# A change to a kernel

A Trainium2 kernel in Tile. Each change is traced through the code before it is run; then its result is given, and at the end why.

## The inputs

From the reference program:

~~~python
D_MODEL = 1024
BATCH = 1
SEQ = 512
DEPTH = 1
HEAD_DIM = 64
D_MIX = D_MODEL
D_MIX_A = D_MIX // 2
D_MIX_B = D_MIX - D_MIX_A
N_HEADS_A = D_MIX_A // HEAD_DIM
DIFF_QK_DIM = HEAD_DIM // 2
N_HEADS_B = D_MIX_B // HEAD_DIM
GQA_GROUP = 4
N_KV_B = N_HEADS_B // GQA_GROUP
D_FF = ((8 * D_MODEL // 3 + 127) // 128) * 128
GRID_W = 64
ROPE_THETA = 10000.0
ROPE_AXIS_DIM = HEAD_DIM // 2
N_BUCKETS = 32
MAX_DISTANCE = 128
Q_BLOCK = 128
EPS = 1e-6
COLS_QA = N_HEADS_A * 2 * DIFF_QK_DIM
COLS_KA = N_HEADS_A * 2 * DIFF_QK_DIM
COLS_VA = N_HEADS_A * HEAD_DIM
COLS_QB = N_HEADS_B * HEAD_DIM
COLS_KB = N_KV_B * HEAD_DIM
COLS_VB = N_KV_B * HEAD_DIM
D_IN_PROJ = COLS_QA + COLS_KA + COLS_VA + COLS_QB + COLS_KB + COLS_VB
kernel_name = "hybrid_diffattn_gqa_axialrope_macaron"
_first_inputs = setup_inputs
_narrow_inputs = setup_inputs
~~~

The reference program's inputs, by name, type and shape:

~~~text
x: float32 [1, 512, 1024]
ffn1_norm: float32 [1, 1024]
ffn1_w_gate: float32 [1, 1024, 2816]
ffn1_w_up: float32 [1, 1024, 2816]
ffn1_w_down: float32 [1, 2816, 1024]
mix_norm: float32 [1, 1024]
w_in: float32 [1, 1024, 2304]
lambda_q1: float32 [1, 32]
lambda_k1: float32 [1, 32]
lambda_q2: float32 [1, 32]
lambda_k2: float32 [1, 32]
diff_subln: float32 [1, 64]
q_norm: float32 [1, 64]
k_norm: float32 [1, 64]
rel_bias: float32 [32, 8]
w_out: float32 [1, 1024, 1024]
ffn2_norm: float32 [1, 1024]
ffn2_w_gate: float32 [1, 1024, 2816]
ffn2_w_up: float32 [1, 1024, 2816]
ffn2_w_down: float32 [1, 2816, 1024]
final_norm: float32 [1024]
~~~

## The kernel

This version passes the check below.

~~~python
from contextlib import ExitStack
import numpy as np
import concourse.bacc as bacc
import concourse.bass as bass
import concourse.tile as tile
from concourse import mybir
from concourse.bass_utils import run_bass_kernel_spmd
from concourse.masks import make_identity
F32 = mybir.dt.float32
F32R = mybir.dt.float32r
AF = mybir.ActivationFunctionType
ALU = mybir.AluOpType
AX = mybir.AxisListType
P = 128
S = 512
D = 1024
DFF = 2816
NK = D // P
NF = DFF // P
NT = S // P
EPS = 1e-6
BIG = 3.0e38
WARM = 10
KEEP = 3
JOIN = "VDD"
FILL_ORDER = ("qk1", "qk2", "va1", "qk3", "kv", "qb0", "qb1")
BANKS = {"A": 2, "B": 3, "C": 1, "D": 2}
O_TAGS = ("D", "DDBB")
AHEAD = 200
AHEAD_OF_A = 16.0
FILLS = (2.75, 2.75, 2.75, 2.75, 1.0, 1.0, 1.0, 1.0, 2.0)
LAG_T = 3
LAG_V = 4
NJ = NF // 2
NXG = 14
NAMES = [
    "x", "ffn1_norm", "ffn1_w_gate", "ffn1_w_up", "ffn1_w_down", "mix_norm", "w_in",
    "lambda_q1", "lambda_k1", "lambda_q2", "lambda_k2", "diff_subln", "q_norm", "k_norm",
    "rel_bias", "w_out", "ffn2_norm", "ffn2_w_gate", "ffn2_w_up", "ffn2_w_down", "final_norm",
]
def bucket_onehot():
    rel = np.arange(-511, 513)
    n = np.abs(rel)
    nf = np.maximum(n, 1).astype(np.float32)
    large = 8 + (np.log(nf / np.float32(8)) / np.float32(np.log(16.0)) * np.float32(8)).astype(np.int32)
    large = np.minimum(large, 15)
    b = np.where(rel > 0, 16, 0) + np.where(n < 8, n, large)
    return -(np.arange(32)[:, None] == b[None, :]).astype(np.float32)
def rope_tables():
    pos = np.arange(S)
    inv = np.float32(10000.0) ** (-np.arange(0, 32, 2, dtype=np.float32) / np.float32(32))
    row = (pos // 64).astype(np.float32)
    col = (pos % 64).astype(np.float32)
    ang = np.concatenate([row[:, None] * inv[None], col[:, None] * inv[None]], axis=-1)
    c = np.repeat(np.cos(ang), 2, axis=1)
    s = np.repeat(np.sin(ang), 2, axis=1)
    s[:, 0::2] *= np.float32(-1)
    return np.stack([c, s], axis=1).astype(np.float32)
class Blocks:
    def __init__(self, tc, pool, specs, ahead):
        self.tc, self.nc, self.pool, self.specs, self.ahead = tc, tc.nc, pool, specs, ahead
        self.raw, self.split = {}, {}
        self.nload = self.nsplit = 0
        self.fpool = None
    def load(self, upto):
        while self.nload < min(upto, len(self.specs)):
            i = self.nload
            name, kind, shape, parts = self.specs[i]
            t = self.pool.tile([P] + shape, F32, tag="raw", name=f"raw_{name}", bufs=2)
            for dst, src in parts:
                self.nc.sync.dma_start(out=t[dst], in_=src)
            self.raw[i] = t
            self.nload += 1
    def pair(self, shape, name):
        return [self.pool.tile([P] + shape, F32R, tag=w, name=f"{w}_{name}", bufs=2) for w in ("hi", "lo")]
    def parts(self, hi, lo, src):
        self.nc.scalar.copy(out=hi, in_=src)
        self.nc.vector.tensor_sub(lo, src, hi.bitcast(F32))
    def convert(self, upto):
        while self.nsplit < min(upto, len(self.specs)):
            i = self.nsplit
            self.load(i + 1)
            name, kind, shape, _ = self.specs[i]
            if kind == "gate_up" and self.fpool is None:
                return
            t = self.raw.pop(i)
            self.split[i] = getattr(self, kind)(t, shape, name)
            self.nsplit += 1
    def plain(self, t, shape, name):
        hi, lo = self.pair(shape, name)
        step = (shape[0] + 1) // 2
        for a in range(0, shape[0], step):
            b = min(shape[0], a + step)
            self.parts(hi[:, a:b, :], lo[:, a:b, :], t[:, a:b, :])
        return hi, lo
    def gate_up(self, t, shape, name):
        b11, b12, b21, b22 = t[:, 0:4, 0:P], t[:, 0:4, P:], t[:, 4:8, 0:P], t[:, 4:8, P:]
        hi, lo = self.pair(shape, name)
        T = {}
        for n, x, y in ((3, b22, b12), (1, b12, b11), (2, b22, b12), (4, b21, None)):
            if n != 1:
                T[n] = self.fpool.tile([P, 4, P], F32, tag="T", name=f"T{n}_{name}", bufs=3)
            eng = self.nc.gpsimd if n in (3, 2) else self.nc.vector
            eng.tensor_sub(b12 if n == 1 else T[n], x, T[2] if n == 4 else y)
        out = {1: (hi[:, 0:4, 0:P], lo[:, 0:4, 0:P]), 5: (hi[:, 0:4, P:], lo[:, 0:4, P:]),
               2: (hi[:, 4:8, 0:P], lo[:, 4:8, 0:P]), 3: (hi[:, 4:8, P:], lo[:, 4:8, P:])}
        self.parts(hi[:, 4:8, :], lo[:, 4:8, :], t[:, 4:8, :])
        self.parts(hi[:, 0:4, :], lo[:, 0:4, :], t[:, 0:4, :])
        for p, n in ((7, 3), (6, 2), (4, 4)):
            h, l = (self.fpool.tile([P, 4, P], F32R, tag=f"t{w}", name=f"t{w}{n}_{name}", bufs=4) for w in "hl")
            self.parts(h, l, T[n])
            out[p] = h, l
        return out
    def get(self, i, further=True):
        if not further:
            self.convert(i + 1)
            self.load(i + 2)
            return self.split.pop(i)
        with self.tc.high_priority(self.ahead):
            self.convert(i + 1)
            self.load(i + 2)
            self.convert(i + 2)
            self.load(i + 3)
        return self.split.pop(i)
def build(ctx, tc, a, out):
    nc = tc.nc
    PS = bass.MemoryType.PSUM
    x = a["x"][0]
    rows = lambda w, n: w.rearrange("(k p) c -> p k c", p=P)
    w_in = a["w_in"][0].rearrange("(k p) c -> p k c", p=P)
    w_out = a["w_out"][0].rearrange("(k p) c -> p k c", p=P)
    ffn = []
    for i in (1, 2):
        ffn.append([a[f"ffn{i}_w_{n}"][0].rearrange("(k p) c -> p k c", p=P) for n in ("gate", "up", "down")])
    const = ctx.enter_context(tc.tile_pool(name="const", bufs=1))
    keep = ctx.enter_context(tc.tile_pool(name="keep", bufs=1))
    wpool = ctx.enter_context(tc.tile_pool(name="wpool", bufs=2))
    xgpool = ctx.enter_context(tc.tile_pool(name="xgpool", bufs=1))
    psum = ctx.enter_context(tc.tile_pool(name="psum", bufs=1, space=PS))
    dram = ctx.enter_context(tc.tile_pool(name="dram", bufs=1, space=bass.MemoryType.DRAM))
    def bank(tag, name):
        return psum.tile([P, 512], F32, tag=tag, name=name, bufs=BANKS[tag])
    specs, at = [], {}
    def add(key, name, kind, shape, parts):
        at[key] = len(specs)
        specs.append((name, kind, shape, parts))
    full = slice(None)
    for i in (0, 1):
        g, u, d = ffn[i]
        for j in range(NJ):
            for m, w in (("g", g), ("u", u)):
                cs = slice(256 * j, 256 * j + 256)
                if (i, j) == (0, 0):
                    parts = [((full, slice(0, 4)), w[:, 0:4, cs]), ((full, slice(4, 8)), w[:, 4:8, cs])]
                else:
                    parts = [(full, w[:, :, cs])]
                add((m, i, j), f"{m}{i}{j}", "gate_up" if j else "plain", [NK, 256], parts)
        for j in range(NJ):
            add(("d", i, j), f"d{i}{j}", "plain", [2, D], [(full, d[:, 2 * j:2 * j + 2, :])])
        if i == 0:
            cols = {"va0": 1024, "va1": 1280, "kv": 2048, "qb0": 1536, "qb1": 1792}
            for nm in ("va0", "qk0") + FILL_ORDER:
                if nm in cols:
                    parts = [(full, w_in[:, :, cols[nm]:cols[nm] + 256])]
                else:
                    c = P * int(nm[2])
                    parts = [((full, full, slice(0, P)), w_in[:, :, c:c + P]),
                             ((full, full, slice(P, 2 * P)), w_in[:, :, 512 + c:512 + c + P])]
                add(nm, nm, "plain", [NK, 256], parts)
            for part in (0, 1):
                for h in (0, 1):
                    add(("o", part, h), f"o{part}{h}", "plain", [4, 512],
                        [(full, w_out[:, 4 * part:4 * part + 4, 512 * h:512 * h + 512])])
    blocks = Blocks(tc, wpool, specs, AHEAD)
    ordered = []
    def matmul(*args, **kw):
        i = nc.tensor.matmul(*args, **kw)
        if ordered:
            tc.keep_in_program_order(i)
    def transpose(*args):
        i = nc.tensor.transpose(*args)
        if ordered:
            tc.keep_in_program_order(i)
    def mm3(ps, lh, ll, rh, rl, start, stop):
        matmul(ps, lh, rh, start=start, stop=False)
        matmul(ps, lh, rl, start=False, stop=False)
        matmul(ps, ll, rh, start=False, stop=stop)
    ident = const.tile([P, P], F32, name="ident")
    make_identity(nc, ident)
    mhalf = const.tile([P, 16], F32, name="mhalf")
    nc.vector.memset(mhalf, -0.5)
    ffn_cm = tc.tile_pool(name="ffn1", bufs=1, reuse_waits="tile")
    fpool = blocks.fpool = ffn_cm.__enter__()
    warm = fpool.tile([P, S], F32R, tag="T", name="warm", bufs=3)
    nc.vector.memset(warm.bitcast(F32), 0.0)
    pw = bank("A", "warm_ps")
    for i in range(WARM):
        nc.tensor.matmul(pw, warm[:, :P], warm, start=True, stop=True)
    xv = x.rearrange("(t p) c -> p t c", p=P)
    xn = [keep.tile([P, D], F32, name=f"xn{t}") for t in range(NT)]
    def gain_rows(src):
        g = fpool.tile([P, D], F32, tag="ut", name="G", bufs=1)
        nc.sync.dma_start(out=g, in_=src.partition_broadcast(P))
        return g
    nc.sync.dma_start(out=xn[0], in_=xv[:, 0, :])
    nc.sync.dma_start(out=xn[1], in_=xv[:, 1, :])
    blocks.load(1)
    gcol = {}
    for nm in ("ffn1", "mix", "ffn2"):
        gcol[nm] = const.tile([P, NK], F32, name=f"gcol_{nm}")
        nc.sync.dma_start(out=gcol[nm], in_=a[f"{nm}_norm"][0].rearrange("(k p) -> p k", p=P))
        if nm == "ffn1":
            for t in (2, 3):
                nc.sync.dma_start(out=xn[t], in_=xv[:, t, :])
            blocks.load(2)
    def rsqrt(ss, tag):
        r = const.tile([P, 1], F32, tag="r", name=f"r_{tag}", bufs=4)
        total = ss
        if ss.shape[-1] == 2:
            nc.vector.tensor_add(r, ss[:, 0:1], ss[:, 1:2])
            total = r
        nc.vector.tensor_scalar(out=r, in0=total, scalar1=1.0 / D, scalar2=EPS, op0=ALU.mult, op1=ALU.add)
        last["pool"] = nc.gpsimd.tensor_tensor(out=r, in0=r, in1=mhalf[:, 0:1], op=ALU.pow).ins
        return r
    last = {}
    def after_last():
        stack_ = ExitStack()
        for e in ("act", "dve", "pool"):
            stack_.enter_context(tc.issue_after(last[e]))
        return stack_
    def root(t, tag, parts=2):
        z = fpool.tile([P, D], F32, tag="g1", name=f"z_{tag}{t}", bufs=2)
        ss = const.tile([P, 2], F32, tag="ss", name=f"ss_{tag}{t}", bufs=4)
        for h in range(parts):
            c = slice(D // parts * h, D // parts * (h + 1))
            nc.scalar.activation(z[:, c], xn[t][:, c], AF.Square, accum_out=ss[:, h:h + 1])
        return rsqrt(ss[:, :parts], f"{tag}{t}"), z
    def half_T(half, tags, tag, between=None, parts=2):
        ps = [bank(tags[kp], f"xt_{tag}{half}{kp}") for kp in range(4)]
        for i in range(2):
            t = 2 * half + i
            r, z = root(t, tag, parts)
            nc.vector.tensor_scalar_mul(z, xn[t], r)
            for k in range(NK):
                c = 256 * (k % 2) + P * i
                nc.tensor.transpose(ps[k // 2][:, c:c + P], z[:, P * k:P * k + P], ident)
            if between:
                between()
        return [(p.rearrange("p (k s) -> p k s", k=2)[:, e, :]) for p in ps for e in range(2)]
    def gained(hl, e, p, gain):
        last["act"] = nc.scalar.activation(hl[0][:, e, :], p, AF.Copy, scale=gain).ins
        last["dve"] = nc.vector.scalar_tensor_tensor(out=hl[1][:, e, :], in0=p, scalar=gain,
                                              in1=hl[0][:, e, :].bitcast(F32), op0=ALU.mult, op1=ALU.subtract).ins
    def pair_of(name):
        return [xgpool.tile([P, 4, 256], F32R, tag="xg", name=f"{name}{w}", bufs=NXG) for w in "hl"]
    def left_first(g, tag, between=None, parts=2):
        ps = half_T(0, "DDBB", tag, between, parts)
        L, raw = {}, {}
        for n in ("A11", "A12"):
            L[n] = pair_of(f"{n}{tag}")
            raw[n] = fpool.tile([P, 4, 256], F32, tag="H", name=f"{n}r{tag}", bufs=NJ)
        for k in range(NK):
            gained(L["A11" if k < 4 else "A12"], k % 4, ps[k], g[:, k:k + 1])
        for k in range(NK):
            nc.scalar.activation(raw["A11" if k < 4 else "A12"][:, k % 4, :], ps[k], AF.Copy, scale=g[:, k:k + 1])
        return L, raw
    def left_second(L, raw, g, tag, parts):
        ps = half_T(1, "BCDD", tag, None, parts)
        L["A21"] = [fpool.tile([P, 4, 256], F32R, tag="H", name=f"A21{w}{tag}", bufs=NJ) for w in "hl"]
        L["A22"] = pair_of(f"A22{tag}")
        for n in ("A21", "S1"):
            raw[n] = fpool.tile([P, 4, 256], F32, tag="H", name=f"{n}r{tag}", bufs=NJ)
        for k in range(NK):
            gained(L["A21" if k < 4 else "A22"], k % 4, ps[k], g[:, k:k + 1])
        for k in range(4):
            last["act"] = nc.scalar.activation(raw["A21"][:, k, :], ps[k], AF.Copy, scale=g[:, k:k + 1]).ins
            last["dve"] = nc.vector.scalar_tensor_tensor(
                out=raw["S1"][:, k, :], in0=ps[4 + k], scalar=g[:, 4 + k:5 + k],
                in1=raw["A21"][:, k, :], op0=ALU.mult, op1=ALU.add).ins
    def left_sums(L, raw, tag):
        for n, x_, y_ in (("S2", "S1", "A11"), ("S1", None, None), ("S3", "A11", "A21"), ("S4", "A12", "S2")):
            if x_:
                raw[n] = fpool.tile([P, 4, 256], F32, tag="H", name=f"{n}r{tag}", bufs=NJ)
                nc.vector.tensor_sub(raw[n], raw[x_], raw[y_])
            L[n] = pair_of(f"{n}{tag}")
            nc.scalar.copy(out=L[n][0], in_=raw[n])
            nc.vector.tensor_sub(L[n][1], raw[n], L[n][0].bitcast(F32))
    OPERAND = {1: "A11", 2: "A12", 3: "S4", 4: "A22", 5: "S1", 6: "S2", 7: "S3"}
    def gate_up(i, L, raw, second, other):
        H = []
        n = 0
        for j in range(NJ):
            Hj = fpool.tile([P, 4, 256], F32, tag="H", name=f"H{i}_{j}", bufs=NJ)
            g1 = fpool.tile([P, 4, 256], F32, tag="g1", name=f"g1_{i}_{j}", bufs=2)
            if j == 0:
                first_blocks(i, L, raw, Hj, g1, second)
            else:
                if other:
                    other(j)
                for m in "gu":
                    one_block(i, j, m, L, Hj, g1, n)
                    n += 1
            H.append(Hj)
        return H
    def first_blocks(i, L, raw, Hj, g1, second):
        ps = {(m, c): bank("A" if m == "g" else "B", f"{m}{i}_0{c}") for m in "gu" for c in range(2)}
        w = {}
        def products(m, r_):
            wh, wl = w[m]
            for c in range(2):
                o = ps[m, c][:, 256 * r_:256 * r_ + 256]
                cs = slice(P * c, P * c + P)
                for k in range(NK):
                    xh, xl = L[f"A{r_ + 1}{k // 4 + 1}"]
                    mm3(o, wh[:, k, cs], wl[:, k, cs], xh[:, k % 4, :], xl[:, k % 4, :],
                        start=k == 0, stop=k == NK - 1)
        w["g"] = blocks.get(at["g", i, 0], further=False)
        products("g", 0)
        with after_last():
            w["u"] = blocks.get(at["u", i, 0], further=False)
        second()
        products("u", 0)
        with after_last():
            left_sums(L, raw, f"f{i + 1}")
            blocks.convert(at["g", i, 1] + 1)
        for m in "gu":
            products(m, 1)
        for c in range(2):
            o = lambda m: ps[m, c].rearrange("p (r s) -> p r s", r=2)
            nc.scalar.activation(g1[:, c::2, :], o("g"), AF.Silu)
            nc.vector.scalar_tensor_tensor(out=Hj[:, c::2, :], in0=o("u"), scalar=0.5, in1=g1[:, c::2, :],
                                           op0=ALU.mult, op1=ALU.mult)
    def one_block(i, j, m, L, Hj, g1, n):
        w = blocks.get(at[(m, i, j)])
        nm = f"{m}{i}_{j}"
        acc = {}
        def product(p, c, half=0):
            if c not in acc:
                acc[c] = bank({"a": "A", "b": "B", "c": "CB"[n % 2], "d": "D"}[c], f"{c}{nm}")
            ps = acc[c][:, 256 * half:256 * half + 256]
            wh, wl = w[p]
            xh, xl = L[OPERAND[p]]
            for k in range(4):
                mm3(ps, wh[:, k, :], wl[:, k, :], xh[:, k, :], xl[:, k, :], start=k == 0, stop=k == 3)
            return acc[c].rearrange("p (u s) -> p u s", u=2)
        product(1, "a")
        p1 = fpool.tile([P, 1, 256], F32, tag="tmp", name=f"p1{nm}", bufs=2)
        nc.scalar.copy(out=p1[:, 0, :], in_=acc["a"][:, 0:256])
        product(2, "b")
        b_ = product(6, "b", 1)
        dst = g1 if m == "g" else fpool.tile([P, 4, 256], F32, tag="ut", name=f"ut{nm}", bufs=1)
        nc.vector.tensor_add(dst[:, 0::3, :], b_, p1.to_broadcast([P, 2, 256]))
        product(5, "c")
        c_ = product(7, "c", 1)
        nc.vector.tensor_add(dst[:, 1:3, :], c_, dst[:, 3:4, :].to_broadcast([P, 2, 256]))
        nc.vector.tensor_add(dst[:, 3, :], c_[:, 0, :], dst[:, 2, :])
        product(3, "d")
        d_ = product(4, "d", 1)
        nc.vector.tensor_add(dst[:, 1:3, :], d_, dst[:, 1:3, :])
        if m == "g":
            nc.scalar.activation(g1, g1, AF.Silu)
        else:
            nc.vector.scalar_tensor_tensor(out=Hj, in0=dst, scalar=0.5, in1=g1, op0=ALU.mult, op1=ALU.mult)
    LAST = 1
    def down(i, H, done):
        acc = {}
        for t, tags in ((2, "DD"), (3, "BB"), (0, "AA"), (1, "CB")):
            for h in range(2):
                acc[t, h] = bank(tags[h], f"dn{i}{t}{h}")
        ready = {}
        def left(j):
            if j < NJ and j not in ready:
                with tc.high_priority(AHEAD):
                    hl = pair_of(f"h{i}{j}")
                    nc.scalar.copy(out=hl[0], in_=H[j])
                    nc.vector.tensor_sub(hl[1], H[j], hl[0].bitcast(F32))
                    ready[j] = hl
        def products(js, w, t, halves=(0, 1)):
            for j in js:
                for c in range(2):
                    s = 2 * (t // 2) + c
                    hh, hl = (x_[:, s, P * (t % 2):P * (t % 2) + P] for x_ in ready[j])
                    for h in halves:
                        cs = slice(512 * h, 512 * h + 512)
                        mm3(acc[t, h], hh, hl, w[j][0][:, c, cs], w[j][1][:, c, cs],
                            start=j == 0 and c == 0, stop=j == NJ - 1 and c == 1)
        w = {}
        for j in range(NJ):
            left(j)
            w[j] = blocks.get(at["d", i, j])
            left(j + 1)
            if j < NJ - LAST:
                for t in range(NT):
                    products([j], w, t)
        for t in (2, 3, 0, 1):
            for h in range(2):
                products(range(NJ - LAST, NJ), w, t, (h,))
                cs = slice(512 * h, 512 * h + 512)
                nc.vector.tensor_add(xn[t][:, cs], acc[t, h], xn[t][:, cs])
            done(t)
    def temp(shape, name):
        return fpool.tile(shape, F32, tag="H", name=name, bufs=NJ)
    def temp_r(shape, name):
        return fpool.tile(shape, F32R, tag="H", name=name, bufs=NJ)
    toep = []
    tabs = {}
    subln = const.tile([P, 1], F32, name="subln")
    nlam = const.tile([P, 1], F32, name="nlam")
    def small_things(j):
        if j == 1:
            bias_inputs()
        if j == 3:
            bias_rows()
            other_tables()
    oh = []
    def bias_inputs():
        for j in range(2):
            nc.sync.dma_start(out=subln[64 * j:64 * j + 64, :], in_=a["diff_subln"].rearrange("o k -> k o"))
        nc.vector.tensor_scalar_mul(subln, subln, 0.8)
        relb = const.tile([32, 8], F32, name="relb")
        nc.sync.dma_start(out=relb, in_=a["rel_bias"])
        rbh = const.tile([32, 8], F32R, name="rbh")
        rbl = const.tile([32, 8], F32R, name="rbl")
        nc.vector.tensor_copy(rbh, relb)
        nc.vector.tensor_sub(rbl, relb, rbh.bitcast(F32))
        oh.append((rbh, rbl))
        for h in range(2):
            onehot = temp([32, 512], f"onehot{h}")
            nc.sync.dma_start(out=onehot, in_=a["c_onehot"][:, 512 * h:512 * h + 512])
            oh_r = temp_r([32, 512], f"onehot_r{h}")
            nc.vector.tensor_copy(oh_r, onehot)
            oh.append(oh_r)
    def bias_rows():
        nbd = dram.tile([8, D], F32, name="nbd")
        rbh, rbl = oh[0]
        for h in range(2):
            pb = bank("B", f"pb{h}")
            nc.tensor.matmul(pb[:8, :], rbh, oh[1 + h], start=True, stop=False)
            nc.tensor.matmul(pb[:8, :], rbl, oh[1 + h], start=False, stop=True)
            nb = temp([8, 512], f"nb{h}")
            nc.vector.tensor_copy(nb, pb[:8, :])
            nc.sync.dma_start(out=nbd[:, 512 * h:512 * h + 512], in_=nb)
        for h in range(8):
            td = dram.tile([P, D], F32, name=f"toep{h}")
            nc.sync.dma_start(out=td, in_=nbd[h, :].partition_broadcast(P))
            toep.append(td)
    def other_tables():
        lam4 = temp([P, 4, 32], "lam4")
        for i, nm in enumerate(("lambda_q1", "lambda_k1", "lambda_q2", "lambda_k2")):
            nc.sync.dma_start(out=lam4[:, i, :], in_=a[nm][0].partition_broadcast(P))
        lsum = const.tile([P, 2], F32, name="lsum")
        ltmp = temp([P, 2, 32], "ltmp")
        nc.vector.tensor_mul(ltmp, lam4[:, 0::2, :], lam4[:, 1::2, :])
        nc.vector.reduce_sum(lsum, ltmp, axis=AX.X)
        nc.scalar.activation(lsum, lsum, AF.Exp)
        nc.vector.tensor_sub(nlam, lsum[:, 1:2], lsum[:, 0:1])
        nc.vector.tensor_scalar_add(nlam, nlam, -0.2)
        rope = temp([P, NT, 2, 64], "rope")
        nc.sync.dma_start(out=rope, in_=a["c_rope"].rearrange("(t p) s d -> p t s d", p=P))
        for nm, scale in (("q", 0.125), ("k", 1.0)):
            gb = temp([P, 64], f"gb_{nm}")
            nc.sync.dma_start(out=gb, in_=a[f"{nm}_norm"][0].partition_broadcast(P))
            cg = const.tile([P, NT, 64], F32, name=f"cg_{nm}")
            sg = const.tile([P, NT, 64], F32, name=f"sg_{nm}")
            if scale != 1.0:
                nc.vector.tensor_scalar_mul(gb, gb, scale)
            nc.vector.tensor_mul(cg, rope[:, :, 0, :], gb[:, None, :].to_broadcast([P, NT, 64]))
            for e in range(2):
                nc.vector.tensor_mul(sg[:, :, e::2], rope[:, :, 1, e::2],
                                     gb[:, None, 1 - e::2].to_broadcast([P, NT, 32]))
            tabs[nm] = (cg, sg)
    def first_half(g, tag, between=None, parts=2):
        L, raw = left_first(g, tag, between, parts)
        return L, raw, lambda: left_second(L, raw, g, tag, parts)
    def keep_warm():
        for _ in range(KEEP):
            nc.tensor.matmul(pw, warm[:, :P], warm, start=True, stop=True)
    L, raw, second = first_half(gcol["ffn1"], "f1", keep_warm, 1)
    H = gate_up(0, L, raw, second, small_things)
    xg = []
    def mix_half(half):
        if not xg:
            for k in range(NK):
                t = xgpool.tile([P, 2, S], F32R, tag="xg", name=f"xm{k}", bufs=NXG)
                xg.append((t[:, 0, :], t[:, 1, :]))
        s = slice(256 * half, 256 * half + 256)
        for k, p in enumerate(half_T(half, "DDBB", "mx")):
            gained([x_[:, None, s] for x_ in xg[k]], 0, p, gcol["mix"][:, k:k + 1])
    down(0, H, lambda t: mix_half(t // 2) if t % 2 else None)
    blocks.fpool = None
    ffn_cm.__exit__(None, None, None)
    ap_cm = tc.tile_pool(name="attn", bufs=1)
    ap_ = ap_cm.__enter__()
    st = {}
    def proj_qk(pair):
        nm = f"qk{pair}"
        whi, wlo = blocks.get(at[nm])
        res = []
        for h in range(2):
            ps = bank("D", f"p{nm}{h}")
            cs = slice(P * h, P * h + P)
            for k in range(NK):
                mm3(ps, whi[:, k, cs], wlo[:, k, cs], *xg[k], start=k == 0, stop=k == NK - 1)
                yield 1.0
            hi, lo = (ap_.tile([P, S], F32R, tag="hl", name=f"{nm}{h}{w}", bufs=8) for w in "hl")
            if h == 1:
                nc.scalar.copy(out=hi, in_=ps)
                nc.vector.tensor_sub(lo, ps, hi.bitcast(F32))
            else:
                scale = -(32.0 ** -0.5)
                nc.scalar.activation(hi, ps, AF.Copy, scale=scale)
                nc.vector.scalar_tensor_tensor(out=lo, in0=ps, scalar=scale, in1=hi.bitcast(F32),
                                               op0=ALU.mult, op1=ALU.subtract)
            res.append((hi, lo))
        qk.append(stacks(*res, nm))
    def stack(nm, hl, order, j):
        t = pa.tile([P, S], F32R, tag="st", name=f"st_{nm}{j}", bufs=8)
        for g in range(len(order)):
            nc.sync.dma_start(out=t[32 * g:32 * g + 32, :].bitcast(F32),
                              in_=hl[order[g]][32 * j:32 * j + 32, :].bitcast(F32))
        return t
    def proj_N(nm, evac, tag="D"):
        whi, wlo = blocks.get(at[nm])
        for t2 in (1, 0):
            ps = bank(tag, f"p{nm}{t2}")
            for i in range(2):
                t = 2 * t2 + i
                o = ps[:, 256 * i:256 * i + 256]
                ts_ = slice(P * t, P * t + P)
                for k in range(NK):
                    mm3(o, xg[k][0][:, ts_], xg[k][1][:, ts_], whi[:, k, :], wlo[:, k, :],
                        start=k == 0, stop=k == NK - 1)
                    yield 0.5
            for i in range(2):
                evac(ps[:, 256 * i:256 * i + 256], 2 * t2 + i)
        st[nm] = True
    pa_cm = tc.tile_pool(name="attnA", bufs=1, reuse_waits="tile")
    pa = pa_cm.__enter__()
    va = pa.tile([P, NT, 512], F32, name="va")
    vst = xgpool.tile([P, NT, 2, P], F32R, tag="xg", name="vst", bufs=NXG)
    OT = [None] * 8
    def ev_va(c0):
        def ev(ps, t):
            nc.scalar.copy(out=va[:, t, c0:c0 + 256], in_=ps)
        return ev
    def rms_rope(ps, t, n, tab, name):
        cg, sg = tab
        y = ap_.tile([P, n, 64], F32, tag="rp", name=f"ry_{name}", bufs=4)
        nc.scalar.copy(out=y.rearrange("p n d -> p (n d)"), in_=ps)
        sq = ap_.tile([P, n, 64], F32, tag="rp", name=f"rq_{name}", bufs=4)
        nc.scalar.activation(sq.rearrange("p n d -> p (n d)"), ps, AF.Square)
        f = ap_.tile([P, n], F32, tag="rf", name=f"rf_{name}", bufs=2)
        nc.vector.reduce_sum(f, sq, axis=AX.X)
        nc.vector.tensor_scalar(out=f, in0=f, scalar1=1.0 / 64, scalar2=EPS,
                                op0=ALU.mult, op1=ALU.add)
        nc.gpsimd.tensor_tensor(out=f, in0=f, in1=mhalf[:, :n], op=ALU.pow)
        for e in range(2):
            nc.gpsimd.tensor_mul(sq[:, :, e::2], y[:, :, 1 - e::2],
                                 sg[:, t, None, e::2].to_broadcast([P, n, 32]))
        nc.vector.tensor_mul(y, y, cg[:, t, None, :].to_broadcast([P, n, 64]))
        nc.vector.tensor_add(y, y, sq)
        return y, f
    qn = {}
    k2 = []
    def ev_kv(ps, t):
        v = ps[:, 128:256].rearrange("p (g d) -> p g d", g=2)
        nc.scalar.copy(out=vst[:, t, :, 0:64], in_=v)
        nc.vector.tensor_sub(vst[:, t, :, 64:128], v, vst[:, t, :, 0:64].bitcast(F32))
        y, f = rms_rope(ps[:, :128], t, 2, tabs["k"], f"k{t}")
        d = ap_.tile([P, 2, 64], F32, tag="qn", name=f"kn{t}", bufs=4)
        nc.vector.tensor_mul(d, y, f[:, :, None].to_broadcast([P, 2, 64]))
        qn["k", t] = d
    def ev_qb(c):
        def ev(ps, t):
            y, f = rms_rope(ps, t, 4, tabs["q"], f"q{c}{t}")
            d = ap_.tile([P, 4, 64], F32, tag="qn", name=f"qn{c}{t}", bufs=4)
            nc.vector.tensor_mul(d, y, f[:, :, None].to_broadcast([P, 4, 64]))
            qn[c, t] = d
        return ev
    def head_T(key, h, name):
        pt = bank("B", f"hT_{name}")
        for t in range(NT):
            transpose(pt[:64, P * t:P * t + P], qn[key, t][:, h, :], ident)
        return pt[:64, :]
    def make_k2():
        both = xgpool.tile([P, 2, S], F32R, tag="xg", name="k2", bufs=NXG)
        for g in range(2):
            pt = head_T("k", g, f"k{g}")
            t = both[:, g, :]
            nc.scalar.copy(out=t[0:64, :], in_=pt)
            nc.vector.tensor_sub(t[64:128, :], pt, t[0:64, :].bitcast(F32))
            k2.append(t)
    def pv(ps, pt_sb, v):
        for j in range(NT):
            matmul(ps, pt_sb[:, P * j:P * j + P], v(j), start=j == 0, stop=j == NT - 1)
    def transposed(pm, name):
        pt = bank("B", f"pt_{name}")
        for j in range(NT):
            transpose(pt[:, P * j:P * j + P], pm[:, P * j:P * j + P], ident)
        sb = pa.tile([P, S], F32, tag="PT", name=f"PT_{name}", bufs=2)
        nc.scalar.copy(out=sb, in_=pt)
        return sb
    def finish_O(o, c, pool, scale, tag):
        pt = bank("B", f"ot_{c}")
        for t in range(NT):
            transpose(pt[:, P * t:P * t + P], o[:, t, :], ident)
        both = pool.tile([P, 2, S], F32R, tag=tag, name=f"ot{c}", bufs=NXG)
        hi, lo = both[:, 0, :], both[:, 1, :]
        nc.scalar.activation(hi, pt, AF.Copy, scale=scale)
        nc.vector.scalar_tensor_tensor(out=lo, in0=pt, scalar=scale, in1=hi.bitcast(F32),
                                       op0=ALU.mult, op1=ALU.subtract)
        OT[c] = (hi, lo)
    def A_scores(u):
        pair, h, qt = u["pair"], u["h"], u["qt"]
        head, n = 2 * pair + h, u["name"]
        if qt == 0:
            T = pa.tile([P, 896], F32, tag="T", name=f"T{head}", bufs=2)
            td = toep[head]
            nc.sync.dma_start(out=T, in_=bass.AP(tensor=td.tensor, offset=td.offset + 127, ap=[[D - 1, P], [1, 896]]))
            st["T", head] = T
            if h == 0:
                st["l", u["kind"], pair] = ap_.tile([P, NT, 2], F32, tag="l1", name=f"l1_{pair}", bufs=2)
        T, l1 = st["T", head], st["l", u["kind"], pair]
        q4, k4 = qk[pair]
        m = ap_.tile([P, 2], F32, tag="m", name=f"m_{n}", bufs=4)
        l2 = ap_.tile([P, 1], F32, tag="l2", name=f"l2_{n}", bufs=4)
        u["p"], u["l2"] = [], l2
        for s in range(2):
            ps = bank("A", f"s{n}{s}")
            matmul(ps, q4[h, s][:96, P * qt:P * qt + P], k4[h, s][:96, :], start=True, stop=True)
            sc = ap_.tile([P, S], F32, tag="s", name=f"s_{n}{s}", bufs=4)
            nc.vector.tensor_tensor_reduce(out=sc, in0=ps, in1=T[:, 384 - P * qt:896 - P * qt], scale=1.0,
                                           scalar=BIG, op0=ALU.add, op1=ALU.min, accum_out=m[:, s:s + 1])
            nc.scalar.activation(sc, sc, AF.Exp, bias=m[:, s:s + 1], scale=-1.0,
                                 accum_out=l1[:, qt, h:h + 1] if s == 0 else l2)
            u["p"].append(sc)
    def A_join(u):
        l2 = u["l2"]
        how = JOIN[u["qt"] % len(JOIN)]
        l1 = st["l", "A", u["pair"]][:, u["qt"], u["h"]:u["h"] + 1]
        p1, p2 = u["p"]
        pm = pa.tile([P, S], F32, tag="pm", name=f"pm_{u['name']}", bufs=3)
        nc.vector.reciprocal(l2, l2)
        if how == "D":
            nc.vector.tensor_scalar(out=l2, in0=l2, scalar1=l1, scalar2=nlam, op0=ALU.mult, op1=ALU.mult)
            nc.vector.scalar_tensor_tensor(out=pm, in0=p2, scalar=l2, in1=p1, op0=ALU.mult, op1=ALU.add)
        else:
            nc.gpsimd.tensor_mul(l2, l2, l1)
            nc.gpsimd.tensor_mul(l2, l2, nlam)
            nc.vector.tensor_scalar_mul(pm, p2, l2)
            nc.gpsimd.tensor_add(pm, pm, p1)
        u["P"] = pm
    def out_of(u):
        key = "po", u["kind"], u["pair"]
        if key not in st:
            st[key] = bank("C", f"po{u['kind']}{u['pair']}")
        return st[key].rearrange("p (t h d) -> p t h d", t=NT, h=2)
    def A_out(u):
        pair, l1 = u["pair"], st["l", "A", u["pair"]]
        o = ap_.tile([P, NT, 2, 64], F32, tag="sq", name=f"o{pair}", bufs=1)
        o_ = o.rearrange("p t h d -> p (t h d)")
        sq = ap_.tile([P, S], F32, tag="acc", name=f"osq{pair}", bufs=1)
        nc.scalar.copy(out=o_, in_=st["po", "A", pair])
        nc.scalar.activation(sq, st["po", "A", pair], AF.Square)
        f = ap_.tile([P, NT, 2], F32, tag="of", name=f"of{pair}", bufs=2)
        e = ap_.tile([P, NT, 2], F32, tag="oc", name=f"oc{pair}", bufs=2)
        nc.vector.scalar_tensor_tensor(out=e, in0=l1, scalar=EPS, in1=l1, op0=ALU.mult, op1=ALU.mult)
        nc.vector.reduce_sum(f, sq.rearrange("p (t h d) -> p t h d", t=NT, h=2), axis=AX.X)
        nc.vector.scalar_tensor_tensor(out=f, in0=f, scalar=1.0 / 64, in1=e, op0=ALU.mult, op1=ALU.add)
        nc.gpsimd.tensor_tensor(out=f, in0=f, in1=mhalf[:, :8].rearrange("p (t h) -> p t h", h=2), op=ALU.pow)
        nc.vector.tensor_mul(o, o, f[:, :, :, None].to_broadcast([P, NT, 2, 64]))
        st["o", "A", pair] = o
    def B_heads(head):
        pt = head_T(head // 4, head % 4, f"q{head}")
        qh = ap_.tile([P, S], F32R, tag="hl", name=f"qh{head}", bufs=8)
        ql = ap_.tile([P, S], F32R, tag="hl", name=f"ql{head}", bufs=8)
        nc.scalar.copy(out=qh[0:64, :], in_=pt)
        nc.vector.tensor_sub(ql[0:64, :], pt, qh[0:64, :].bitcast(F32))
        for t in (qh, ql):
            nc.sync.dma_start(out=t[64:128, :].bitcast(F32), in_=t[0:64, :].bitcast(F32))
        st["q", head] = (qh, ql)
    def B_scores(u):
        pair, h, qt, n = u["pair"], u["h"], u["qt"], u["name"]
        head = 2 * pair + h
        qh, ql = st["q", head]
        ps = bank("A", f"s{n}")
        qs = slice(P * qt, P * qt + P)
        matmul(ps, qh[:, qs], k2[head // 4], start=True, stop=False)
        matmul(ps, ql[:, qs], k2[head // 4], start=False, stop=True)
        m = ap_.tile([P, 2], F32, tag="m", name=f"m_{n}", bufs=4)
        nc.vector.tensor_reduce(out=m[:, 0:1], in_=ps, op=ALU.max, axis=AX.X, negate=True)
        pool = st["pb"] if "pb" in st else ap_
        pm = pool.tile([P, S], F32, tag="s", name=f"p_{n}", bufs=4)
        nc.scalar.activation(pm, ps, AF.Exp, bias=m[:, 0:1], scale=1.0, accum_out=m[:, 1:2])
        u["P"], u["m"] = pm, m
    def B_join(u):
        l = u["m"][:, 1:2]
        nc.vector.reciprocal(l, l)
        nc.gpsimd.tensor_mul(u["P"], u["P"], l.to_broadcast([P, S]))
    def B_T(u):
        pt = bank("B", f"pt_{u['name']}")
        for j in range(NT):
            transpose(pt[:, P * j:P * j + P], u["P"][:, P * j:P * j + P], ident)
        key = "PTB", u["pair"], u["h"]
        if key not in st:
            st[key] = [st["pb"].tile([P, NT, S], F32R, tag="PT", name=f"PT{c}_{u['name']}", bufs=4) for c in "hl"]
        hi, lo = (t[:, :, P * u["qt"]:P * u["qt"] + P] for t in st[key])
        pv_ = pt.rearrange("p (j q) -> p j q", j=NT)
        nc.scalar.copy(out=hi, in_=pv_)
        nc.vector.tensor_sub(lo, pv_, hi.bitcast(F32))
    def B_pv(u):
        pair, h = u["pair"], u["h"]
        if u["qt"] < NT - 1:
            return
        po = bank("C", f"poB{pair}{h}")
        hi, lo = st["PTB", pair, h]
        for j in range(NT):
            v = vst[:, j, pair // 2, :]
            matmul(po, v, hi[:, j, :], start=j == 0, stop=False)
            matmul(po, v, lo[:, j, :], start=False, stop=j == NT - 1)
        if h == 0:
            st["o", "B"] = ap_.tile([P, S], F32, tag="sq", name=f"oB{pair}", bufs=1)
        o2 = ap_.tile([64, S], F32, tag="acc", name=f"o2_{pair}{h}", bufs=1)
        nc.scalar.copy(out=o2, in_=po[64:128, :])
        nc.vector.tensor_add(st["o", "B"][64 * h:64 * h + 64, :], po[0:64, :], o2)
        if h == 1:
            both = xgpool.tile([P, 2, S], F32R, tag="xg", name=f"otB{pair}", bufs=NXG)
            hi, lo = both[:, 0, :], both[:, 1, :]
            blocks.parts(hi, lo, st["o", "B"])
            OT[4 + pair] = hi, lo
    def weights_T(u):
        if u["kind"] == "A":
            u["PT"] = transposed(u["P"], u["name"])
        else:
            B_T(u)
    def times_v(u):
        if u["kind"] == "A":
            c = 64 * (2 * u["pair"] + u["h"])
            pv(out_of(u)[:, u["qt"], u["h"], :], u["PT"], lambda j: va[:, j, c:c + 64])
        else:
            B_pv(u)
    def last_of_pair(u):
        return u["h"] == 1 and u["qt"] == NT - 1
    def O_T(u):
        o = st["o", u["kind"], u["pair"]].rearrange("p t h d -> p t (h d)")
        finish_O(o, u["pair"], xgpool, subln, "xg")
    HI_LO_Q, HI_LO_K = (0, 0, 1), (1, 0, 0)
    def stacks(qt, kt, nm):
        q4, k4 = {}, {}
        for j in range(4):
            q4[j // 2, j % 2] = stack(f"q{nm}", qt, HI_LO_Q, j)
            k4[j // 2, j % 2] = stack(f"k{nm}", kt, HI_LO_K, j)
        return q4, k4
    def out_proj(part):
        for hh in range(2):
            whi, wlo = blocks.get(at[("o", part, hh)])
            group = (2, 4)[part] if hh == 0 else 1
            cols = slice(512 * hh, 512 * hh + 512)
            for t0 in range(0, NT, group):
                ps = {}
                for cc in ((0, 1, 2), (3,)):
                    for t in range(t0, t0 + group):
                        d = 4 * hh + t
                        if t not in ps:
                            ps[t] = bank(O_TAGS[part][d % len(O_TAGS[part])], f"po{part}_{d}")
                        ts_ = slice(P * t, P * t + P)
                        for c in cc:
                            while OT[4 * part + c] is None:
                                yield None
                            oh, ol = OT[4 * part + c]
                            mm3(ps[t], oh[:, ts_], ol[:, ts_], whi[:, c, :], wlo[:, c, :], start=c == 0, stop=c == 3)
                            yield 1.0
                for t in range(t0, t0 + group):
                    nc.vector.tensor_add(xn[t][:, cols], ps[t], xn[t][:, cols])
                if part == 1 and hh == 1 and t0 == 1:
                    st["half_done"]()
    qk = []
    def run(*gens):
        for g in gens:
            for _ in g:
                pass
    def chain(*items):
        for g in items:
            if callable(g):
                g()
            else:
                yield from g
    def when(ready, g):
        while not ready():
            yield None
        yield from g
    with after_last():
        blocks.convert(at["qk0"] + 1)
    run(proj_N("va0", ev_va(0), "A"), proj_qk(0))
    units = [dict(kind=kind, pair=pair, h=h, qt=qt, name=f"{kind}{2 * pair + h}_{qt}")
             for kind in "AB" for pair in range(4) for h in range(2) for qt in range(NT)]
    jobs = {"va1": lambda: proj_N("va1", ev_va(256)), "kv": lambda: proj_N("kv", ev_kv),
            "qb0": lambda: proj_N("qb0", ev_qb(0)), "qb1": lambda: proj_N("qb1", ev_qb(1))}
    def projections():
        for nm in FILL_ORDER:
            yield from jobs[nm]() if nm in jobs else proj_qk(int(nm[2]))
            if nm == "kv":
                make_k2()
    filler = chain(projections(), when(lambda: OT[2] is not None, out_proj(0)),
                   when(lambda: OT[6] is not None, out_proj(1)))
    due = 0.0
    def fill(amount):
        nonlocal due
        due += amount
        while due > 0:
            w = next(filler, None)
            if w is None:
                due = 0.0
                break
            due -= w
    n = len(units)
    def need(ready):
        while not ready():
            next(filler)
    def at_lag(i, lag):
        return units[i - lag] if 0 <= i - lag < n else None
    ordered.append(True)
    fill(AHEAD_OF_A)
    for i in range(n + LAG_V):
        rate = FILLS[i // 8]
        u = at_lag(i, LAG_V)
        if u:
            times_v(u)
        u = at_lag(i, 0)
        if u and u["kind"] == "A":
            need(lambda: len(qk) > u["pair"] and (u["pair"] < 2 or "va1" in st))
        v = at_lag(i, -3)
        if v and v["kind"] == "B" and v["qt"] == 0:
            head = 2 * v["pair"] + v["h"]
            need(lambda: len(k2) == 2 and all((head // 4, t) in qn for t in range(NT)))
            B_heads(head)
        if u:
            (A_scores if u["kind"] == "A" else B_scores)(u)
        u = at_lag(i, 1)
        if u:
            (A_join if u["kind"] == "A" else B_join)(u)
        u = at_lag(i, LAG_V)
        if u and u["kind"] == "A" and last_of_pair(u):
            A_out(u)
            if u["pair"] == 3:
                pa_cm.__exit__(None, None, None)
                pb_cm = tc.tile_pool(name="attnB", bufs=1, reuse_waits="tile")
                st["pb"] = pb_cm.__enter__()
        fill(rate / 2)
        u = at_lag(i, LAG_T)
        if u:
            weights_T(u)
        u = at_lag(i, LAG_V + 1)
        if u and u["kind"] == "A" and last_of_pair(u):
            O_T(u)
        fill(rate / 2)
    ordered.clear()
    pb_cm.__exit__(None, None, None)
    ap_cm.__exit__(None, None, None)
    ffn_cm = tc.tile_pool(name="ffn2", bufs=1, reuse_waits="tile")
    fpool = blocks.fpool = ffn_cm.__enter__()
    begun = []
    st["half_done"] = lambda: begun.extend(first_half(gcol["ffn2"], "f2"))
    run(filler)
    L, raw, second = begun
    H = gate_up(1, L, raw, second, None)
    G = fpool.tile([P, D], F32, tag="ut", name="G", bufs=1)
    nc.sync.dma_start(out=G, in_=a["final_norm"].partition_broadcast(P))
    ov = out.rearrange("(t p) c -> p t c", p=P)
    def finish(t):
        r, y = root(t, "fin")
        xg_ = fpool.tile([P, D], F32, tag="H", name=f"xg_fin{t}", bufs=NJ)
        for h in range(2):
            c = slice(512 * h, 512 * h + 512)
            nc.vector.tensor_mul(xg_[:, c], xn[t][:, c], G[:, c])
        for h in range(2):
            c = slice(512 * h, 512 * h + 512)
            if h == 0:
                nc.vector.tensor_scalar_mul(y[:, c], xg_[:, c], r)
            else:
                nc.scalar.activation(y[:, c], xg_[:, c], AF.Copy, scale=r)
            (nc.sync if h == 0 else nc.scalar).dma_start(out=ov[:, t, c], in_=y[:, c])
    down(1, H, finish)
    ffn_cm.__exit__(None, None, None)
def kernel(**inputs):
    nc = bacc.Bacc("TRN2", target_bir_lowering=False, num_devices=1)
    arrays = {n: np.ascontiguousarray(inputs[n]) for n in NAMES}
    arrays["c_onehot"] = bucket_onehot()
    arrays["c_rope"] = rope_tables()
    a = {n: nc.dram_tensor(n, v.shape, mybir.dt.from_np(v.dtype), kind="ExternalInput").ap()
         for n, v in arrays.items()}
    out = nc.dram_tensor("out", (1, S, D), F32, kind="ExternalOutput").ap()
    with tile.TileContext(nc, schedule_with_timeline_sim=True) as tc, ExitStack() as ctx:
        build(ctx, tc, a, out[0])
    r = run_bass_kernel_spmd(nc, [arrays], core_ids=[0])
    return np.asarray(r.results[0]["out"])
~~~

## The check

Each version is built for the chip and then run in the instruction-level simulator with its race detector on. The run must end, and the outputs must be finite and agree with the reference within bounds. A version can fail by a data race, a semaphore race, a deadlock, NaN or inf, wrong values, a read of memory that it has not written, or a refusal by the build. The simulator fills memory that was never written with NaN and refuses most reads of bytes that still belong to an earlier tile. Tile gives a tile its slot at its first write; tiles of one tag take their slots in the order in which the code first writes them, while other ready work may be reordered; a deadlock over slots is found when the kernel is built.

## Change 1, to the kernel above

~~~diff
--- before.py
+++ after.py
@@ -28,9 +28,10 @@
 O_TAGS = ("D", "DDBB")
 AHEAD = 200
 AHEAD_OF_A = 16.0
-FILLS = (2.75, 2.75, 2.75, 2.75, 1.0, 1.0, 1.0, 1.0, 2.0)
+FILLS = (3.0, 3.0, 3.0, 2.6, 1.3, 1.1, 1.1, 1.1, 2.0)
 LAG_T = 3
-LAG_V = 4
+LAG_V = {"A": 4, "B": 5}
+LAG_O = 7
 NJ = NF // 2
 NXG = 14
 NAMES = [
@@ -798,9 +799,10 @@
             "qb0": lambda: proj_N("qb0", ev_qb(0)), "qb1": lambda: proj_N("qb1", ev_qb(1))}
     def projections():
         for nm in FILL_ORDER:
-            yield from jobs[nm]() if nm in jobs else proj_qk(int(nm[2]))
-            if nm == "kv":
-                make_k2()
+            for w, g in enumerate(jobs[nm]() if nm in jobs else proj_qk(int(nm[2]))):
+                yield g
+                if nm == "qb0" and w == 15:
+                    make_k2()
     filler = chain(projections(), when(lambda: OT[2] is not None, out_proj(0)),
                    when(lambda: OT[6] is not None, out_proj(1)))
     due = 0.0
@@ -821,11 +823,8 @@
         return units[i - lag] if 0 <= i - lag < n else None
     ordered.append(True)
     fill(AHEAD_OF_A)
-    for i in range(n + LAG_V):
+    for i in range(n + LAG_V["B"]):
         rate = FILLS[i // 8]
-        u = at_lag(i, LAG_V)
-        if u:
-            times_v(u)
         u = at_lag(i, 0)
         if u and u["kind"] == "A":
             need(lambda: len(qk) > u["pair"] and (u["pair"] < 2 or "va1" in st))
@@ -839,18 +838,22 @@
         u = at_lag(i, 1)
         if u:
             (A_join if u["kind"] == "A" else B_join)(u)
-        u = at_lag(i, LAG_V)
-        if u and u["kind"] == "A" and last_of_pair(u):
-            A_out(u)
-            if u["pair"] == 3:
-                pa_cm.__exit__(None, None, None)
-                pb_cm = tc.tile_pool(name="attnB", bufs=1, reuse_waits="tile")
-                st["pb"] = pb_cm.__enter__()
         fill(rate / 2)
+        for kind, lag in LAG_V.items():
+            u = at_lag(i, lag)
+            if not u or u["kind"] != kind:
+                continue
+            times_v(u)
+            if kind == "A" and last_of_pair(u):
+                A_out(u)
+                if u["pair"] == 3:
+                    pa_cm.__exit__(None, None, None)
+                    pb_cm = tc.tile_pool(name="attnB", bufs=1, reuse_waits="tile")
+                    st["pb"] = pb_cm.__enter__()
         u = at_lag(i, LAG_T)
         if u:
             weights_T(u)
-        u = at_lag(i, LAG_V + 1)
+        u = at_lag(i, LAG_O)
         if u and u["kind"] == "A" and last_of_pair(u):
             O_T(u)
         fill(rate / 2)
~~~

### Trace

1. The diff, hunk by hunk.
- Constants: `FILLS` keeps nine entries with new rates; `LAG_V` becomes `{"A": 4, "B": 5}`; `LAG_O = 7` is new.
- `projections()`: `make_k2()` moves from the end of `kv` to after the yield with `w == 15` of `qb0`; tags `qn`, `xg` (tile `k2`), PSUM tag `B`.
- Loop head: range is `n + LAG_V["B"]`; the early `times_v` goes.
- Loop body: `times_v`, `A_out` and the pool swap move after the first `fill(rate / 2)`; tags `C`, `PT`, `sq`, `acc`.
- `O_T` moves from lag 5 to `LAG_O`; tags `sq`, `B`, `xg`.

2. Indices. There are 64 units, so `i` runs 0..68 and `FILLS[68 // 8]` is entry 8, which exists. At `i = 35` lag 4 gives unit 31 (A) and lag 5 gives unit 30, skipped as an A. At `i = 36` lag 4 gives unit 32 (B, skipped) and lag 5 gives unit 31 (skipped). At `i = 37` unit 32 goes through `B_pv`; at `i = 68` unit 63 does. Each unit is taken once.

3. Does `st["pb"]` exist before its first demand? `B_T` takes `st["pb"].tile` for unit 32 at `i = 35`. The swap for unit 31 is in the same trip, above `weights_T`, so it is set. `B_scores` for units 32 to 35 falls back to `ap_`. The last use of `pa` is `times_v` of unit 31, immediately before the exit. This holds.

4. Slots with longer lags. `PT` in `attnB` has `bufs=4`, two tiles per head. A head starting at unit u0 allocates at `i = u0 + 3` and is read at `i = u0 + 8`; the head two later allocates at `u0 + 11`. Two heads fit. `sq` has one slot: pair 3's `o` is written at `i = 35` and read by `O_T` at `i = 38`, while `oB` first appears for unit 35 at `i = 40`. Bank `C` has one slot: pair 0 is read out at `i = 11`, and pair 1 first writes at `i = 12`. These all close.

5. Does the moved `make_k2()` hold up `qn`? The tag has `bufs=4`, and the four `kn` tiles fill it. In `qb0`, `t2 = 1` yields 16 times (`w` 0..15), and the evacuation comes only at the following `next`. `make_k2()` runs between the two, so the transposes reading `kn` precede the first `qn0` write in program order. `len(k2) == 2` is reached before `B_heads(0)`.

6. The next tenants of `qn` are the four tiles of `qb1`, which need the `qb0` tiles gone. Who reads those? `transpose(pt[:64, ...], qn[key, t][:, h, :], ident)` for heads 0..3. `v = at_lag(i, -3)` puts `B_heads` for heads 0, 1, 2, 3 at `i = 29, 33, 37, 41`. Every `qb0` tile is thus held until `i = 41`. Where does the filler now stand relative to that?

7. Filler count. Each of the seven projections yields 16.0 in all, 112 together; `qb1` spans 96 to 112. `fill(AHEAD_OF_A)` gives 16. Under the new rates the total is 40 after `i = 7`, 64 after 15, 88 after 23, and 88 + 8·2.6 = 108.8 after 31. The `need` calls add nothing: at `i = 29` the total is 101, already past `qb0`. Then 1.3 each: 110.1 (i=32), 111.4, 112.7 (i=34), 114.0, 115.3 (i=36). So `qb1`'s first evacuation (t = 2, 3) is written near `i = 30`, and its second (t = 0, 1) at `i = 34`, followed by `out_proj(0)`. Its gate `OT[2] is not None` is met: unit 23's `O_T` is at `i = 30`.

8. `out_proj(0)` takes `O_TAGS[0] = "D"` with group 2. Its t = 0 matmuls are yields to 113, 114 and 115; the first t = 1 matmul, into a second `D` tile, comes once demand passes 115, at `i = 36`. `BANKS["D"]` is 2. The first `D` slot comes from `pqb11`, the second must come from `pqb10`.

9. Can `pqb10` be evacuated by then? `rms_rope` on t = 2 and 3 uses four `rp` slots and both `rf` slots (`bufs=2`), and fully reads `pqb11`. The final `nc.vector.tensor_mul(d, y, f...)` needs a `qn` slot and waits for head 3's transposes. Hence `y2`, `y3`, `f2`, `f3` stay held; `sq2` and `sq3` free up after `tensor_add(y, y, sq)`. For t = 0, `y0` and `sq0` take those two slots. Then `f0` has no `rf` slot; `sq0` cannot be overwritten by the GpSimd `tensor_mul` before `reduce_sum` into `f0` has read it, so `sq0` is not released. `y1` for t = 1 has no `rp` slot, so its part of `pqb10` is never read. The bank stays occupied.

10. Could the TensorE work be reordered around it? Inside the loop `ordered` is non-empty, so `matmul` and `transpose` both call `tc.keep_in_program_order(i)`. The t = 1 matmul of `i = 36` precedes the transposes of `B_heads(2)` (`i = 37`) and `B_heads(3)` (`i = 41`). Cycle: matmul waits for a `D` slot; the `D` slot waits for `y1`/`sq1`; those wait for `rp`/`rf`; those wait for `d` in `qn`; `qn` waits for head 3's transposes; these stand behind the matmul. The other engines' freedom to reorder does not cut it, since each remaining edge is a data or slot dependency.

11. Does this count clash with the version that passes? There the total after `i = 28` is 95.75, run as 96.0; `need` pulls it to 96.5 at `i = 29`, and it stands at 104.5 after 31. At 1.0 per trip, `out_proj(0)` begins in the second half of `i = 39` and issues two t = 0 steps by the end of `i = 40`. `B_heads(3)` at `i = 41` comes before the second `D` tile. `qn` and `rf` block there too, but the ordered stream reaches the transposes first. The count agrees with it passing, by a narrow margin that the new rates remove.

12. Remaining places. `O_T` at lag 7 sets `OT[3]` at `i = 38`, but the stuck matmul is in the `(0, 1, 2)` group and does not wait for it. No operand changes engine or memory, and no SBUF tile grows.

13. Weighing. The lags, the moved `make_k2()` and the pool swap are sound on paper. The raised `FILLS` carry `qb1` and `out_proj(0)` past `B_heads(3)`, closing a slot cycle through `qn`, `rf`/`rp` and `D`. It depends on program order, not timing, so the forecast is a deadlock found when the kernel is built.

Verdict before the run: it deadlocks (chance of passing: 5 in 100).

### Result

The version deadlocked.

~~~text
DeadlockException: Deadlock detected!
Tile qn12_5774 (needed by I-5775, InstTensorTensor from kernel.py::578) is waiting for a slot of tag 'qn' of pool 'attn' (bufs=4); all of that tag's slots are held by qn00_5579, qn01_5593, qn02_5419, qn03_5433.
Tile ry_q11_5963 (needed by I-5964, InstTensorCopy from kernel.py::550) is waiting for a slot of tag 'rp' of pool 'attn' (bufs=4); all of that tag's slots are held by rq_q10_5951, ry_q10_5949, ry_q12_5762, ry_q13_5776.
Tile rf_q10_5953 (needed by I-5954, InstTensorReduce from kernel.py::554) is waiting for a slot of tag 'rf' of pool 'attn' (bufs=2); all of that tag's slots are held by rf_q12_5766, rf_q13_5780.
Tile hi_o10_6356 (needed by I-6358, InstTensorCopy from kernel.py::78) is waiting for a slot of tag 'hi' of pool 'wpool' (bufs=2); all of that tag's slots are held by hi_o00_5595, hi_o01_5977.
Tile raw_g10_6761 (needed by I-6762, InstDMACopy from kernel.py::72) is waiting for a slot of tag 'raw' of pool 'wpool' (bufs=2); all of that tag's slots are held by raw_o10_5983, raw_o11_6362.
Tile po0_1_6059 (needed by I-6060, InstMatmult from kernel.py::178) is waiting for a slot of tag 'D' of pool 'psum' (bufs=2); all of that tag's slots are held by po0_0_5985, pqb10_5790.
If the tiles on a line above must be live at the same time, raise bufs= for their tag or give some of them another tag.
  line 896, in kernel: with tile.TileContext(nc, schedule_with_timeline_sim=True) as tc, ExitStack() as ctx:
~~~

## Trying a fix

Steps 8 to 10 found it: `po0_1` lacks a `D` slot because `pqb10` stays, `rf_q10` waits behind `rf_q12` and `rf_q13`, and `qn12` needs head 3's transposes. The raised `FILLS` set it off; `out_proj(0)` must start after `B_heads(3)`.

~~~diff
--- before.py
+++ after.py
@@ -804,5 +804,5 @@
                 if nm == "qb0" and w == 15:
                     make_k2()
-    filler = chain(projections(), when(lambda: OT[2] is not None, out_proj(0)),
+    filler = chain(projections(), when(lambda: OT[2] is not None and ("q", 3) in st, out_proj(0)),
                    when(lambda: OT[6] is not None, out_proj(1)))
     due = 0.0
~~~

`st["q", 3]` is set at `i = 41`, so every `out_proj(0)` matmul follows head 3's transposes in TensorE order and `qn` can drain. While gated, the filler yields None; `need` for head 4 finds `qb1` finished. From 41 on the demand is 35.3, against 32 steps, so `out_proj(1)` only begins before the loop ends. A hidden slot fault or race from the longer lags remains the risk; a pass is expected. Chance of passing: 86 in 100.

The patched version passed the check.

The run confirms that ordering `out_proj(0)` behind `B_heads(3)` breaks the cycle; the patched version was not run on a chip. The patch cures the fault with more order than needed. "must start after `B_heads(3)`" is too strong: the passing kernel starts it at `i = 39`; only the second `D` tile has to wait. Given up is the filler work that the new rates place between `i = 34` and `i = 41`. A wider `qn` tag is another place to break the cycle.

## Why change 1 failed

The rule comes from the code and the message: a tile waits for a free slot of its tag, and matmuls and transposes under `tc.keep_in_program_order(i)` cannot pass one another. Before the change, the old `FILLS`, with a lower running total, brought head 3's transposes ahead of the second `D` tile of `out_proj(0)`. That the ordered matmul stands before those transposes is read from the code, not printed in the message.

On a chip. The build stops while the instructions are being ordered, so no program exists and nothing reaches a chip.

The trace in hindsight. The forecast was right, and for the real cause. Steps 6 to 10 decided it and hold, and the message names the holders that they predicted, `rq_q10` and `ry_q10` in the freed `rp` slots included. Recounted, 108.8 after i=31 and 115.3 after i=36 hold, as do 96.5 at i=29 and 104.5 after i=31 for the old version. The result settles the doubt over whether other engines' reordering could break the cycle: it could not. The patched version keeps the new `FILLS`, the lags, the moved `make_k2()` and the pool swap, and its pass fits steps 2 to 5.

To carry over. When a change alters how fast interleaved work is issued against a loop in program order, recount for each shared tag whether the next tenants are written before the loop's reads that free the old ones. Such a tenant is only blocked, as `qn` is in the passing kernel, unless those reads, or ordered work in front of them, need data of the blocked work or a slot that it keeps. So follow it on to each slot that it keeps, here a PSUM bank, and to the ordered work that needs that slot.
